# A change to a kernel

A Trainium2 kernel in raw Bass. Each change is traced through the code before it is run; then its result is given, and at the end why.

## The inputs

From the reference program:

~~~python
D_MODEL = 1024
BATCH = 1
SEQ = 256
DEPTH = 1
GRID_W = 64
CTX_LEN = 256
D_MIX = D_MODEL
RET_DIM = 64
RET_WIDTH = D_MIX // 2
RET_HEADS = RET_WIDTH // RET_DIM
RWKV_DIM = 64
RWKV_WIDTH = D_MIX - RET_WIDTH
RWKV_HEADS = RWKV_WIDTH // RWKV_DIM
DECAY_LORA = 64
ICLR_LORA = 64
GATE_LORA = 128
CHUNK = 128
CONV_W = 3
N_EXPERTS = 16
EC_CAPACITY = 2
D_EXPERT = D_MODEL
ROPE_BASE = 10000.0
NORM_EPS = 1e-6
RWKV_GN_EPS = 64e-5
RET_COLS = 5 * RET_WIDTH
RWKV_SPLITS = (RWKV_WIDTH, RWKV_WIDTH, RWKV_WIDTH, DECAY_LORA, DECAY_LORA, ICLR_LORA, GATE_LORA, GATE_LORA)
RWKV_COLS = sum(RWKV_SPLITS)
D_IN = RET_COLS + RWKV_COLS
DEPTH_2 = 2
HEAD_DIM = 64
N_MIXERS = 4
GROUP_WIDTH = D_MODEL // N_MIXERS
N_HEADS = GROUP_WIDTH // HEAD_DIM
ROPE_THETA = 10000.0
EPS = 1e-6
Q_BLOCK = 128
NEG_INF = -1e30
NSA_CMP_LEN = 32
NSA_CMP_STRIDE = 16
NSA_SLC_LEN = 64
NSA_TOP_N = 16
NSA_WINDOW = 512
NSA_FORCED_LOCAL = 2
DIFF_HALF = HEAD_DIM // 2
MLSTM_CHUNK = 64
MLSTM_CONV = 4
def setup_inputs(seed=0):
    out = dict(first_inputs(seed))
    for name, value in second_inputs(seed + 1).items():
        if name != "x":
            out[name + "_2"] = value
    return out
def setup_inputs(seed=0):
    import zlib
    import numpy as np
    out = dict(_drawn_inputs(seed))
    spreads = {}
    factors = {'rwkv_lnx_b': 5.495,
     'diff_norm_2': 5.199,
     'mlstm_conv_b_2': 4.265,
     'mlstm_norm_2': 7.881,
     'norm_ffn_2': 3.16,
     'nsa_cmp_pos_2': 3.262}
    for name, (base, spread) in spreads.items():
        noise = np.random.default_rng([zlib.crc32(name.encode()), seed]).standard_normal(out[name].shape)
        drawn = base * np.exp(spread * noise) if base else spread * noise
        out[name] = jnp.asarray(drawn.astype(out[name].dtype))
    for name, factor in factors.items():
        out[name] = (out[name] * factor).astype(out[name].dtype)
    return out
~~~

## The kernel

This version passes the check below. Parts that the changes do not touch are left out, as marked.

~~~python
from contextlib import ExitStack
import numpy as np
import concourse.bass as bass
from concourse import mybir
ALU = mybir.AluOpType
ACT = mybir.ActivationFunctionType
AX = mybir.AxisListType.X
F32 = mybir.dt.float32
P = 128
D = 1024
T = 256
KT = D // P
# ... lines 13 to 34 left out
FCH = 6
for _l in range(2):
    STREAM += [("w_in_2", 7 * _l + i) for i in range(7)] + [("w_out_2", 2 * _l + i) for i in range(2)]
    for _i in range(FCH):
        STREAM += [("w_gate_2", FCH * _l + _i), ("w_up_2", FCH * _l + _i)]
    STREAM += [("w_down_2", FCH * _l + _i) for _i in range(FCH)]
class Arena:
    def __init__(self, nc, words):
        self.t = nc.alloc_sbuf_tensor("arena", [P, words], F32)
# ... lines 44 to 61 left out
class WeightStream:
# ... lines 63 to 85 left out
        self.before = [max((m for m in range(n) if place[m] == place[n]), default=-1) for n in range(len(STREAM))]
        self.count = [place[:n + 1].count(place[n]) for n in range(len(STREAM))]
    def slot(self, n):
        at = self.place[n]
        return self.ring[:, at, :] if at < NB else self.extra[:, at - NB, :]
    def load_to(self, sp, end):
        for n in range(self.loaded, min(end, len(STREAM))):
# ... lines 93 to 95 left out
            sp.dma_start(self.slot(n), self.arrays[name][i]).then_inc(self.landed[self.place[n]], 16)
# ... lines 97 to 100 left out
    def await_landed(self, engine, n):
        engine.wait_ge(self.landed[self.place[n]], 16 * self.count[n])
    def take(self, pe):
# ... lines 104 to 106 left out
        return self.slot(n).rearrange("p (k n) -> p k n", n=512)
# ... lines 108 to 128 left out
def modulate_and_norm(nc, K):
    A, W = K.A, K.W
# ... lines 131 to 135 left out
    part = A.temp(2, 512)
# ... lines 137 to 145 left out
    with nc.cleanup_on_exit():
# ... lines 147 to 153 left out
        with nc.Block() as block:
# ... lines 155 to 174 left out
            def _(pe):
# ... lines 176 to 184 left out
                def combine(c):
# ... lines 186 to 188 left out
                    for b in range(4):
                        last = nc.tensor.matmul(K.ps[:, 2 + c % 2, 2 * b:2 * b + 2], part[:, c % 2, P * b:P * b + P], K.sel,
# ... lines 191 to 216 left out
            def _(act):
                def keep_part(c):
# ... lines 219 to 221 left out
                    nc.scalar.activation(part[:, c % 2, :], K.ps[:, c % 2, :], ACT.Copy).then_inc(part_kept, 1)
# ... lines 223 to 294 left out
def project_and_retain(nc, K):
    A, W = K.A, K.W
# ... lines 297 to 311 left out
    parts = {0: ((0, 0, T, 0), (1, P, T, T)), 1: ((0, 0, P, 0), (1, 0, T, P))}
# ... lines 313 to 321 left out
    with nc.cleanup_on_exit():
# ... lines 323 to 330 left out
        with nc.Block() as block:
# ... lines 332 to 344 left out
            def _(pe):
                slot = [-1, None]
                def product(job, bank):
                    s, kind, b, dst, how = job
                    fresh = s != slot[0]
                    if fresh:
                        slot[0], slot[1] = s, W.take(pe)
                    w = slot[1]
# ... lines 353 to 394 left out
                def outputs(b):
# ... lines 396 to 400 left out
                    for d in range(2):
                        y = K.ps[:, 4 + b % 2, T * d:T * d + T]
                        nc.tensor.matmul(y, state[:, d, b, :], q_dec[:, d, b, :], start=True, stop=False, skip_group_check=True)
                        for i in range(2):
                            for t, t0, t1, at in parts[d]:
# ... lines 406 to 573 left out
def project_and_prepare(nc, K):
    A, W = K.A, K.W
    NS = T // C
    K.rwkv_low = A.low
    K.w0, K.w2, K.a2 = A.keep(H), A.keep(512), A.keep(512)
    K.g2 = A.keep(2, 512)
    K.vecs = A.keep(4, 4)
    K.dup_vecs = A.keep(2, H)
    K.masks = A.keep(6, C)
    K.pair_masks = A.keep(2, 2 * C)
    K.reset = A.keep(2, T)
    K.stateT = A.keep(H, HD)
    K.twice = A.keep(P)
    K.fold = K.twice[:, 0:HD]
    K.gn_eps = A.keep(1)
    K.dup_low = A.low
    da, dbk, tot = K.da, K.dbk, K.tot = A.keep(H, T), A.keep(H, NS, 2 * C), A.keep(4, H)
    K.dr = K.prod = None
# ... lines 592 to 604 left out
    with nc.cleanup_on_exit():
# ... lines 606 to 610 left out
        doubled, sums_ready, exp_ready, scaled, dve_step = (K.sem(n) for n in (
            "doubled", "sums_ready", "exp_ready", "scaled", "dve_step"))
        early_in, late_in, cleared, folded = (K.sem(n) for n in ("early_landed", "late_landed", "cleared", "folded"))
        with nc.Block() as block:
# ... lines 615 to 632 left out
            def _(pe):
                slot = [None]
                def job(n):
                    kind, b, dst, tap = jobs[n]
                    if n % 4 == 0:
                        slot[0] = W.take(pe)
                    if n >= 2:
                        pe.wait_ge(convolved, n - 1)
                    w, bank = slot[0], K.ps[:, n % 2, :]
# ... lines 642 to 719 left out
            def _(act):
# ... lines 721 to 735 left out
                for p in range(4):
                    act.wait_ge(sums_ready, p + 1)
# ... lines 738 to 742 left out
            def _(dve):
# ... lines 744 to 756 left out
                def sums(p):
# ... lines 758 to 775 left out
                    nc.vector.tensor_tensor(i[hi], e[hi], g[hi], ALU.add).then_inc(sums_ready, 1)
# ... lines 777 to 817 left out
def rwkv_prepare_stage(nc, K, s):
# ... lines 819 to 821 left out
    K.dup_low = A.low
    K.da = A.keep(H, T)
    K.dbk = A.keep(H, NS, 2 * C)
    K.dr = A.keep(H, T) if lat else None
    K.prod = A.keep(4, T) if lat else None
    K.tot = A.keep(4, H)
# ... lines 828 to 840 left out
    with nc.cleanup_on_exit():
# ... lines 842 to 847 left out
        sums_ready, exp_ready, scaled, dve_step = (K.sem(f"s{s}_{n}") for n in
                                                   ("sums_ready", "exp_ready", "scaled", "dve_step"))
        if lat:
            gl_ready = K.sem(f"s{s}_gl_ready")
        with nc.Block() as block:
# ... lines 853 to 913 left out
            def _(act):
# ... lines 915 to 929 left out
                for p in range(4):
                    act.wait_ge(sums_ready, p + 1)
# ... lines 932 to 940 left out
            def _(dve):
                link = chain(dve, dve_step)
                lo, hi = half
                def sums(p):
# ... lines 945 to 962 left out
                    nc.vector.tensor_tensor(i[hi], e[hi], g[hi], ALU.add).then_inc(sums_ready, 1)
# ... lines 964 to 1000 left out
def rwkv_chunks_stage(nc, K, s):
# ... lines 1002 to 1004 left out
        K.y = A.temp(H, T)
# ... lines 1006 to 1034 left out
    banks, before, holder, turn = [], [], {}, 0
# ... lines 1036 to 1047 left out
    with nc.cleanup_on_exit():
        made = K.sem(f"c{s}_made")
# ... lines 1050 to 1055 left out
        with nc.Block() as block:
            @block.tensor
            def _(pe):
                def chunk(step, d):
                    c = step if d == 0 else NS - 1 - step
# ... lines 1061 to 1071 left out
                def prepare(i, name):
# ... lines 1073 to 1115 left out
                    last.then_inc(made, 1)
# ... lines 1117 to 1151 left out
            def _(act):
                for what, i, name in order:
                    par = i % 2
                    if what == "prepare":
# ... lines 1156 to 1158 left out
                        act.wait_ge(made, n + 1)
# ... lines 1160 to 1197 left out
            def _(pool):
                link = chain(pool, inv_step)
                for i in range(NS):
# ... lines 1201 to 1211 left out
                    for m in range(LEVELS):
                        before_v = at[i, f"v{m - 2}1"] if m >= 2 else at[i - 1, f"v{LEVELS - 1 - m}1"] if i else -1
                        if before_v >= 0:
                            pool.wait_ge(made, before_v + 1)
                        nc.gpsimd.tensor_tensor(heads(lm[:, m % 2]), l, mask(m), ALU.mult).then_inc(lm_ready, 1)
            @block.vector
            def _(dve):
                link = chain(dve, dve_step)
                for what, i, name in order:
                    par = i % 2
                    if what == "prepare":
# ... lines 1223 to 1225 left out
                        dve.wait_ge(made, n + 1)
# ... lines 1227 to 1264 left out
    K.A.high = K.below_latent_v
    rwkv_chunks_stage(nc, K, LAT)
def rwkv_output(nc, K):
# ... lines 1268 to 1273 left out
    part = lambda ap, n: ap[:, 2 * n:2 * n + 2]
    bank = lambda n: K.ps[:, n, :].rearrange("p (h t) -> p h t", t=T)
    half = (slice(0, HD), slice(HD, P))
    with nc.cleanup_on_exit():
# ... lines 1278 to 1282 left out
        with nc.Block() as block:
            @block.tensor
            def _(pe):
                for n in range(4):
                    nc.tensor.matmul(bank(n), K.head_ones, part(y, n), start=True, stop=True).then_inc(mean_made, 1)
# ... lines 1288 to 1329 left out
            def _(act):
                for n in range(4):
                    act.wait_ge(centred, n + 1)
                    nc.scalar.activation(part(sq, n), part(y, n), ACT.Square).then_inc(squared, 1)
# ... lines 1334 to 1337 left out
            def _(dve):
                link = chain(dve, dve_step)
                for n in range(4):
                    dve.wait_ge(mean_made, n + 1)
                    nc.vector.scalar_tensor_tensor(part(y, n), bank(n), -1.0 / HD, part(y, n), ALU.mult,
# ... lines 1343 to 1371 left out
def mixers_out(nc, K):
    A, W = K.A, K.W
    K.x = A.keep(TT, D)
    K.gt2 = A.keep(D)
    K.base = A.low
    K.h2 = A.keep(TT, D)
# ... lines 1378 to 1380 left out
    part = A.temp(2, 512)
# ... lines 1382 to 1386 left out
    with nc.cleanup_on_exit():
# ... lines 1388 to 1392 left out
        with nc.Block() as block:
# ... lines 1394 to 1404 left out
            def _(pe):
# ... lines 1406 to 1414 left out
                def combine(m):
                    pe.wait_ge(part_kept, m + 1)
                    nc.tensor.matmul(K.ps[:, mod_bank[m], :], K.sel[:, 1:2].broadcast_to([P, P]), part[:, m % 2, :],
# ... lines 1418 to 1437 left out
            def _(act):
                act.wait_ge(small, 96)
                nc.scalar.activation(cT, cT, ACT.Silu).then_inc(silued, 1)
                def keep_part(m):
# ... lines 1442 to 1444 left out
                    nc.scalar.activation(part[:, m % 2, :], K.ps[:, mod_bank[m], :], ACT.Copy).then_inc(part_kept, 1)
# ... lines 1446 to 1504 left out
def route_and_experts(nc, K):
    A, W = K.A, K.W
# ... lines 1507 to 1510 left out
    W.extra = A.temp(NX, SLOT)
# ... lines 1512 to 1520 left out
    gu, parts = A.view(A.high, (512,)), A.view(A.high + 512, (2, 512))
# ... lines 1522 to 1534 left out
    K.x_ready, K.place_free = (x_ready, {1: 1, 0: 2}), (y_made, NE + 1)
# ... lines 1536 to 1540 left out
    def tensor(pe):
        def gather(part):
            cols = slice(256 * part, 256 * part + 256)
            for d in range(KT):
                n = KT * part + d
# ... lines 1546 to 1560 left out
        def scatter(e):
# ... lines 1562 to 1564 left out
            for t in (1, 0):
                for n in range(2):
                    last = nc.tensor.matmul(K.ps[:, 2 * t + n, :], scatter_to[:, e, P * t:P * t + P],
                                            parts[:, n, :], start=(e == 0), stop=(e == NE - 1))
# ... lines 1569 to 1635 left out
    def scalar(act):
        def keep_gathered(part):
            for d in range(KT):
                act.wait_ge(gathered, KT * part + d + 1)
                nc.scalar.activation(xsT[:, d, 256 * part:256 * part + 256], K.ps[:, d % 4, 0:256],
# ... lines 1641 to 1653 left out
        for e in range(NE):
# ... lines 1655 to 1670 left out
            for n in range(2):
                last = nc.scalar.activation(parts[:, n, :], K.ps[:, 6 + n, :], ACT.Copy)
# ... lines 1673 to 1752 left out
def mixing(nc, K, layer):
    A, W = K.A, K.W
# ... lines 1755 to 1762 left out
    gain = K.gains[:, 2 * layer, :]
# ... lines 1764 to 1776 left out
    part, negm = A.temp(256), A.temp(2, 4)
# ... lines 1778 to 1780 left out
    lam_init = 0.8 - 0.6 * float(np.exp(-0.3 * layer))
# ... lines 1782 to 1821 left out
    rest_in = [(bias, dram["attn_bias"]), (conv, dram["mlstm_conv_2"][layer]),
               (lam, dram["diff_lambda_2"][layer].partition_broadcast(P)),
               (gate_b, dram["mlstm_gate_b_2"][layer].partition_broadcast(P)), (pos, dram["nsa_cmp_pos_2"][layer]),
               (cmp_w, dram["nsa_cmp_w_2"][layer]), (cmp_bias, dram["cmp_bias"]), (cmp_on, dram["cmp_on"]),
               (wqk, dram["mlstm_wqk_2"][layer]), (tri, dram["tri"]),
               (sub_g, dram["diff_norm_2"][layer].partition_broadcast(P)),
               (head_g, dram["mlstm_norm_2"][layer].partition_broadcast(P))]
    rope_landed, rest_landed, x_ready = K.sem("rope_landed"), K.sem("rest_landed"), K.sem("x_ready")
    K.x_ready = (x_ready, {0: 1, 1: 2})
    squared, ms_ready, xrooted, h_ready, t_made, t_kept, t_scaled = (K.sem(n) for n in (
        "squared", "ms_ready", "xrooted", "h_ready", "t_made", "t_kept", "t_scaled"))
    made, took = K.sem("made"), {"act": K.sem("act_took"), "dve": K.sem("dve_took")}
    once, rotated = layer + 1, K.sem("rotated")
    blocks_ready, conv_ready, uc_ready, ss_ready, rooted, o_ready = (K.shared(n) for n in (
        "blocks_ready", "conv_ready", "uc_ready", "ss_ready", "o_rooted", "o_ready"))
    f_abs, f_exp, f_ln, lf_ready, lam_ready, lam_exp, gates_ready, co_ready = (K.shared(n) for n in (
# ... lines 1838 to 1840 left out
    d_ready = K.shared("d_ready")
# ... lines 1842 to 1851 left out
    def tensor(pe):
        slot = [-1, None]
# ... lines 1854 to 1862 left out
        def job(n, bank):
            s, kind, b, width, dst = jobs[n]
            first = s != slot[0]
            if first:
                slot[0], slot[1] = s, W.take(pe)
            w = slot[1]
# ... lines 1869 to 1883 left out
        def item(name):
# ... lines 1885 to 1925 left out
            else:
                g = int(name[1])
                pe.wait_ge(o_taken, {0: 10, 3: NU}.get(g, NU))
                if g in (1, 2):
                    pe.wait_ge(o_ready, once)
# ... lines 1931 to 1934 left out
            last.then_inc(made, 1)
# ... lines 1936 to 2042 left out
    def scalar(act):
        def item(name):
# ... lines 2045 to 2048 left out
            act.wait_ge(made, n + 1)
# ... lines 2050 to 2076 left out
                last = nc.scalar.activation(em[:, t, :], negm[:, t, :], ACT.Exp)
            last.then_inc(expd, 1)
        def keep(u):
            kind, t, i = units[u]
            act.wait_ge(turned, u + 1)
            if u >= 2:
                act.wait_ge(pv_made, u - 1)
            if kind == "cmp":
                last = nc.scalar.activation(probsT[0:16, u % 2, 0:4, :], K.ps[0:16, 2, :]
                                            .rearrange("p (n q) -> p n q", q=P), ACT.Copy)
            else:
                count = maps(u) * (t + 1)
                for first in range(0, count, 4):
                    some = min(4, count - first)
                    last = nc.scalar.activation(probsT[:, u % 2, first:first + some, :],
                                                K.ps[:, 2 + first // 4, 0:P * some].rearrange("p (n q) -> p n q", q=P), ACT.Copy)
            last.then_inc(pt_kept, 1)
        def norm(place, t):
            act.wait_ge(x_in, x_at[t])
            nc.scalar.activation(h[:, t, :], K.x[:, t, :], ACT.Square, accum_out=sums[:, t:t + 1]).then_inc(squared, 1)
            act.wait_ge(ms_ready, place + 1)
            nc.scalar.activation(xroot[:, t:t + 1], ms[:, t:t + 1], ACT.Sqrt).then_inc(xrooted, 1)
        def keep_turned(place, t):
            act.wait_ge(t_made, 2 * place + 2)
            for k in range(4):
                last = nc.scalar.activation(hT[:, 4 + k, P * t:P * t + P], K.ps[:, 5 - 2 * place, P * k:P * k + P], ACT.Copy,
                                            scale=gain[:, 4 + k:5 + k])
            last.then_inc(t_kept, 1)
        norm(0, 1)
        keep_turned(0, 1)
        norm(1, 0)
        keep_turned(1, 0)
        for name in before_units:
            item(name)
        act.wait_ge(lam_ready, once)
        nc.scalar.activation(lsum, lsum, ACT.Exp).then_inc(lam_exp, 1)
        act.wait_ge(f_abs, once)
        nc.scalar.activation(fa, fa, ACT.Exp, scale=-1.0).then_inc(f_exp, 1)
        exps(0)
        for u in range(NU):
            keep(u)
            if u + 1 < NU:
                exps(u + 1)
            for name in fills[u]:
                item(name)
            if u == 4:
                act.wait_ge(took["act"], ordinal[at["j15"]])
                nc.scalar.activation(gates, ztok[:, :, 128:140], ACT.Sigmoid).then_inc(gates_ready, 1)
                nc.scalar.activation(ztok[:, :, 768:1024], ztok[:, :, 768:1024], ACT.Sigmoid).then_inc(co_ready, 1)
                act.wait_ge(conv_ready, once)
                nc.scalar.activation(uc, uc, ACT.Silu).then_inc(uc_ready, 1)
                act.wait_ge(f_exp, once)
                nc.scalar.activation(fa, fa, ACT.Ln, bias=K.ones[:, 0:1]).then_inc(f_ln, 1)
        act.wait_ge(ss_ready, once)
# ... lines 2131 to 2137 stand in the diff
            n = at[name]
            wide = [P, 2, T]
            dve.wait_ge(made, n + 1)
            t = turned_x[:, rot_count[name] % 2, :].rearrange("p (b t) -> p b t", b=2)
            nc.vector.tensor_tensor(t, K.ps[:, banks[n][0], :].rearrange("p (b t) -> p b t", b=2),
                                    sin.unsqueeze(1).broadcast_to(wide), ALU.mult).then_inc(took["dve"], 1)
            link(nc.vector.tensor_tensor(dst, src, cos.unsqueeze(1).broadcast_to(wide), ALU.mult))
            dve.wait_ge(took["dve"], ordinal[n])
            nc.vector.tensor_tensor(dst, dst, t, ALU.add).then_inc(rotated, 1)
        def maxima(u):
            kind, t, i = units[u]
            n = keys(u)
            dve.wait_ge(scored, u + 1)
            if u >= 2:
                dve.wait_ge(turned, u - 1)
            s = scores[:, u % 2, :, 0:n]
            src = K.ps[:, 0:2, :].rearrange("p a (b t) -> p (a b) t", t=T)
            if kind == "cmp":
                link(nc.vector.memset(s[:, :, 15:16], NEG))
                s, src, m = s[:, :, 0:15], src[:, :, 0:15], cmp_bias[:, t, 0:15]
                n = 15
            else:
                src, m = src[:, :, 0:n], bias[:, 1 if kind == "dil" else 0, t, 0:n]
            nc.vector.scalar_tensor_tensor(s, src, scale.get(kind, 1.0), m.unsqueeze(1).broadcast_to([P, 4, n]),
                                           ALU.mult, ALU.add).then_inc(scores_kept, 1)
            dve.wait_ge(scores_kept, u + 1)
            top_of = nmax[:, u % 2, 0:4]
            if kind == "mlstm":
                link(nc.vector.tensor_reduce(top_of, s, AX, ALU.max, negate=True))
                link(nc.vector.tensor_scalar(top_of, top_of, 0.0, None, ALU.min))
                nc.vector.tensor_tensor(negm[:, t, :].rearrange("p (b a) -> p b a", a=2),
                                        top_of.rearrange("p (a b) -> p b a", a=2),
                                        fsum[:, t, :].rearrange("p (b a) -> p b a", a=2), ALU.subtract).then_inc(maxed, 1)
            else:
                nc.vector.tensor_reduce(top_of, s, AX, ALU.max, negate=True).then_inc(maxed, 1)
        def weigh(u):
            kind, t, i = units[u]
            n = keys(u)
            dve.wait_ge(expd, u + 1)
            s = scores[:, u % 2]
            zz = z[:, u % 2]
            in_order = lambda ap: ap.rearrange("p (b a) -> p a b", a=2)
            if kind == "cmp":
                link(nc.vector.tensor_tensor(s[:, :, 0:16], s[:, :, 0:16], cmp_on[:, t, :].unsqueeze(1)
                                             .broadcast_to([P, 4, 16]), ALU.mult))
                link(nc.vector.tensor_reduce(zz, s[:, :, 0:16], AX, ALU.add))
                nc.vector.tensor_scalar(zz, zz, 1e-30, None, ALU.max).then_inc(p_ready, 1)
                dve.wait_ge(p_ready, u + 1)
                link(nc.vector.reciprocal(zz, zz))
                link(nc.vector.tensor_copy(in_order(coef[:, u % 2, :]), zz.rearrange("p (a b) -> p a b", a=2)))
            elif kind == "diff":
                link(nc.vector.reciprocal(zz, zz))
                link(nc.vector.tensor_scalar(zz[:, 2:4], zz[:, 2:4], nlam[:, 0:1], None, ALU.mult))
                for b in range(2):
# ... lines 2192 to 2197 left out
            elif kind == "mlstm":
                name = f"qk{t}"
                dve.wait_ge(made, at[name] + 1)
# ... lines 2201 to 2209 left out
        def output(u):
# ... lines 2211 to 2224 left out
            elif kind in ("slc", "win"):
                link(nc.vector.tensor_tensor(by_head(part), src, by_coef, ALU.mult))
                nc.vector.tensor_tensor(dst, dst, by_head(part), ALU.add).then_inc(o_taken, 1)
# ... lines 2228 to 2278 left out
        scale_turned(1, 0)
        dve.wait_ge(rest_landed, 16 * len(rest_in))
        lambdas()
        rotate("bq")
        rotate("bk")
        forget_gates()
        dve.wait_ge(lam_exp, once)
        link(nc.vector.tensor_tensor(nlam, lsum[:, 1:2], lsum[:, 0:1], ALU.subtract))
        link(nc.vector.tensor_scalar(nlam, nlam, -lam_init, None, ALU.add))
        maxima(0)
        for u in range(NU):
            weigh(u)
            if u + 1 < NU:
                maxima(u + 1)
            if u:
                output(u - 1)
            if u == 0:
                convolve()
            if u == 1:
                cut_blocks()
            for name in fills[u]:
                if name in turns:
                    rotate(name)
                if name == "f":
                    dve.wait_ge(made, at["f"] + 1)
                    nc.vector.tensor_copy(fsum, K.ps[:, banks[at["f"]][0], 0:8]
                                          .rearrange("p (t h) -> p t h", h=4)).then_inc(took["dve"], 1)
                    dve.wait_ge(took["dve"], ordinal[at["f"]])
                    nc.vector.tensor_tensor(igate, igate, fsum, ALU.subtract).then_inc(d_ready, 1)
            if u == 5:
                dve.wait_ge(f_ln, once)
                nc.vector.tensor_tensor(f, f, fa, ALU.subtract).then_inc(lf_ready, 1)
                dve.wait_ge(co_ready, once)
                link(nc.vector.tensor_tensor(ztok[:, :, 768:1024], ztok[:, :, 768:1024],
                                             head_g.unsqueeze(1).broadcast_to([P, TT, 256]), ALU.mult))
        output(NU - 1)
        link(nc.vector.scalar_tensor_tensor(em, den, -1.0, em, ALU.mult, ALU.max))
        link(nc.vector.tensor_tensor(den, den, em, ALU.max))
        link(nc.vector.reciprocal(den, den))
        for t in range(TT):
            heads = by_head(o[:, t, 512:768])
            link(nc.vector.tensor_tensor(heads, heads, den[:, t, :].unsqueeze(2).broadcast_to([P, 4, HD]), ALU.mult))
            both = o[:, t, 256:768]
            link(nc.vector.tensor_tensor(sq[:, t, :], both, both, ALU.mult))
            link(nc.vector.tensor_reduce(ss[:, t, :], by_head(sq[:, t, :]), AX, ALU.add))
        nc.vector.tensor_scalar(ss, ss, 1.0 / HD, EPS, ALU.mult, ALU.add).then_inc(ss_ready, 1)
        dve.wait_ge(rooted, once)
        link(nc.vector.reciprocal(root, root))
        link(nc.vector.tensor_scalar(root[:, :, 0:4], root[:, :, 0:4], 1.0 - lam_init, None, ALU.mult))
        for t in range(TT):
            both = by_head(o[:, t, 256:768])
            link(nc.vector.tensor_tensor(both, both, root[:, t, :].unsqueeze(2).broadcast_to([P, 8, HD]), ALU.mult))
            heads = by_head(o[:, t, 256:512])
            link(nc.vector.tensor_tensor(heads, heads, sub_g.unsqueeze(1).broadcast_to([P, 4, HD]), ALU.mult))
            ins = nc.vector.tensor_tensor(o[:, t, 512:768], o[:, t, 512:768], ztok[:, t, 768:1024], ALU.mult)
# ... lines 2334 to 2340 stand in the diff
                                    ALU.add).then_inc(x_ready, 1)
    A.high = top
    return sync, tensor, scalar, vector
def feed_forward(nc, K, layer):
    A, W = K.A, K.W
    A.low = K.base
    top = A.high
    last_layer = layer == 1
    hT = A.temp(KT, T)
    gate, up = A.temp(2, 4, 256), A.temp(3, 256)
    first, u2, u3 = A.temp(2, 256), A.temp(2, 256), A.temp(2, 256)
    sums, ms, root = A.temp(4), A.temp(4), A.temp(4)
    hidT, block_sums, hid_sums = A.temp(4, NFT // 2, P), A.temp(2, 4, 1024), A.temp(4, NFT // 2, P)
    h = hid_sums.rearrange("p a b c -> p (a b c)")[:, 0:TT * D].rearrange("p (t d) -> p t d", d=D)
    gain = K.gains[:, 2 * layer + 1, :]
    turned_sums = K.mixT.rearrange("p k t -> p (k t)").rearrange("p (n k t) -> p n k t", n=4, t=P)
    final_gain = K.gt2
    y1, y2, y3 = (gate.rearrange("p a b c -> p (a b c)")[:, 512 * n:512 * n + 512] for n in range(3))
    y4 = gate.rearrange("p a b c -> p (a b c)")[:, 1536:2048]
    final = hT.rearrange("p k t -> p (k t)").rearrange("p (t d) -> p t d", d=D)
    UNITS = 2 * FCH
    pairs = lambda u: min(2, NFT // 2 - 2 * (u // 2)) if u < UNITS else min(2, NFT // 2 - 2 * (u - UNITS))
    START = STREAM.index(("w_gate_2", FCH * layer))
    names = ("m1", "m6", "m5", "m7", "m2", "m4", "m3")
    early = [("m1", 0), ("m1", 1), ("m2", 0), ("m2", 1)]
    steps = early + [(n, u) for u in range(2 * FCH) for n in names if (n, u) not in early]
    step = {s: i + 1 for i, s in enumerate(steps)}
    TAKES = {n: i + 1 for i, n in enumerate(("u2", "u3", "c22", "c21", "c12"))}
    TAIL = 8
    TAIL_ORDER = ("m1", "m6", "m7", "m5", "m4", "m2", "m3")
    x_in, x_at = K.x_ready
    squared, ms_ready, rooted, h_ready, t_made, t_kept, t_scaled = (K.sem(n) for n in (
        "squared", "ms_ready", "rooted", "h_ready", "t_made", "t_kept", "t_scaled"))
    sums_ready, made, took, first_kept = (K.sem(n) for n in (
        "block_sums_ready", "made", "took", "first_kept"))
    gate_opened, gated, hid_opened, hid_ready = (K.sem(n) for n in (
        "gate_opened", "gated", "hid_opened", "hid_ready"))
    y_made, x_ready, dve_step = (K.sem(n) for n in ("y_made", "x_ready", "dve_step"))
    final_in = K.shared("final_gain_landed")
    once, y_kept, ones_sqrt, out_ready = layer + 1, K.shared("y_kept"), K.shared("ones_sqrt"), K.shared("out_ready")
    turned_ready, hid_summed = K.shared("turned_sums_ready"), K.shared("hid_summed")
    K.x_ready, K.place_free = (x_ready, {1: 1, 0: 2}), (y_made, 7)
    def sync(sp):
        W.load_ahead(sp, 3 * FCH)
        if last_layer:
            sp.dma_start(final_gain, K.dram["norm_final_2"].partition_broadcast(P)).then_inc(final_in, 16)
            sp.wait_ge(final_in, 16)
            for n, t in enumerate((1, 0)):
                sp.wait_ge(out_ready, n + 1)
                sp.dma_start(K.out[P * t:P * t + P, :], final[:, t, :]).then_inc(K.out_stored, 16)
            sp.wait_ge(K.out_stored, 32)
    def tensor(pe):
        def product(u, name, w, bank):
            c = u // 2
            pair = w.rearrange("p k (n i f) -> p k n i f", i=2, f=P)
            side = lambda n: block_sums[:, u % 2, n, :].rearrange("p (k n f) -> p k n f", n=2, f=P)
            for n in range(pairs(u)):
                for k in range(4):
                    lhs, rhs = {
                        "m1": lambda: (pair[:, k, n, 0, :], hT[:, k, 0:P]),
                        "m2": lambda: (pair[:, 4 + k, n, 0, :], hT[:, 4 + k, 0:P]),
                        "m3": lambda: (side(3)[:, k, n, :], hT[:, 4 + k, P:T]),
# ... lines 2403 to 2411 left out
            last.then_inc(made, 1)
# ... lines 2413 to 2432 left out
        def unit(u, w):
# ... lines 2434 to 2437 left out
            pe.wait_ge(sums_ready, 4 * u + 2)
            if u == 0:
                pe.wait_ge(t_scaled, 2)
                pe.wait_ge(t_kept, 2)
                pe.wait_ge(turned_ready, 4 * layer + 2)
# ... lines 2443 to 2448 left out
            pe.wait_ge(sums_ready, 4 * u + 3)
            if u == 0:
                pe.wait_ge(turned_ready, 4 * layer + 4)
# ... lines 2452 to 2458 left out
            pe.wait_ge(sums_ready, 4 * u + 4)
            pe.wait_ge(took, 5 * u + TAKES["c22"])
            product(u, "m3", w, a + 2)
        def down(j, name, w):
            s = j // 2
            side = lambda n: block_sums[:, s % 2, n, :].rearrange("p (n d) -> p n d", d=512)[:, j % 2, :]
            part = lambda i, n: w.rearrange("p k n -> p (k n)").rearrange("p (j i n d) -> p j i n d", i=2, n=2, d=512)[:, j % 2, i, n, :]
            lhs, rhs = {
                "m1": lambda: (hidT[:, 0, j, :], part(0, 0)),
                "m2": lambda: (hidT[:, 2, j, :], part(1, 0)),
                "m3": lambda: (hid_sums[:, 3, j, :], part(1, 1)),
# ... lines 2470 to 2476 left out
        for u in range(UNITS):
            unit(u, ws[u] if u < 2 else W.take(pe))
        for j in range(TAIL):
            if j % 2 == 0:
                w = W.take(pe)
                pe.wait_ge(sums_ready, 4 * (UNITS + j // 2) + 4)
            if j == 0:
                pe.wait_ge(gate_opened, FCH)
                pe.wait_ge(took, 5 * (UNITS - 1))
            for n in range(1, 8):
                if j == 0 and n == 4:
                    pe.wait_ge(hid_opened, FCH)
                    pe.wait_ge(took, 5 * UNITS)
                if j % 2 == 0 and n == 3:
                    pe.wait_ge(hid_summed, FCH * layer + j // 2 + 1)
# ... lines 2492 to 2494 left out
                elif j % 2 == 1 and n == 7:
                    last.then_inc(made, 1)
        ws = [W.take(pe) for _ in range(2)]
        pe.wait_ge(sums_ready, 4 * (UNITS + FCH))
        pe.wait_ge(hid_summed, FCH * layer + FCH)
        for name in TAIL_ORDER:
            for j in range(TAIL, NFT // 2):
                last = down(j, name, ws[(j - TAIL) // 2])
                if name == "m1" and j == TAIL:
                    last.then_inc(W.used, 1)
            last.then_inc(y_made, 1)
        pe.wait_ge(y_made, 7)
        nc.tensor.nop().then_inc(W.used, 2)
    def scalar(act):
        def norm(t):
            act.wait_ge(x_in, x_at[t])
            nc.scalar.activation(h[:, t, :], K.x[:, t, :], ACT.Square, accum_out=sums[:, t:t + 1]).then_inc(squared, 1)
            act.wait_ge(ms_ready, t + 1)
            nc.scalar.activation(root[:, t:t + 1], ms[:, t:t + 1], ACT.Sqrt).then_inc(rooted, 1)
        def keep_turned(t):
            act.wait_ge(t_made, 2 * t + 2)
            for k in range(4):
                last = nc.scalar.activation(hT[:, 4 + k, P * t:P * t + P], K.ps[:, 5 + 2 * t, P * k:P * k + P], ACT.Copy,
                                            scale=gain[:, 4 + k:5 + k])
            last.then_inc(t_kept, 1)
        def keep_first(u):
            a, n = 3 * (u % 2), P * pairs(u)
            act.wait_ge(made, step["m1", u])
            if u >= 2:
                act.wait_ge(took, 5 * (u - 2) + TAKES["c21"])
            nc.scalar.activation(first[:, u % 2, 0:n], K.ps[:, a, 0:n], ACT.Copy).then_inc(first_kept, 1)
        norm(0)
        keep_turned(0)
        norm(1)
        keep_first(0)
        keep_first(1)
        keep_turned(1)
        for u in range(UNITS):
            c, a, n = u // 2, 3 * (u % 2), P * pairs(u)
            if u >= 2:
                keep_first(u)
            if u % 2 == 0:
                act.wait_ge(made, step["m2", u])
                if c >= 2:
                    act.wait_ge(hid_opened, c - 1)
                nc.scalar.activation(gate[:, c % 2, 0, 0:n], K.ps[:, a, 0:n], ACT.Silu).then_inc(gate_opened, 1)
                act.wait_ge(took, 5 * u + TAKES["c12"])
                rest = gate[:, c % 2, 1:4, 0:n]
                nc.scalar.activation(rest, rest, ACT.Silu).then_inc(gated, 1)
        act.wait_ge(rooted, 2)
        nc.scalar.activation(root[:, 2:4], K.ones[:, 0:2], ACT.Sqrt).then_inc(ones_sqrt, 1)
        act.wait_ge(y_made, 1)
        act.wait_ge(hid_ready, FCH)
        nc.scalar.activation(y1, K.ps[:, 0, :], ACT.Copy).then_inc(y_kept, 1)
        if last_layer:
            act.wait_ge(ones_sqrt, once)
            for n, t in enumerate((1, 0)):
                act.wait_ge(x_ready, n + 1)
# ... lines 2553 to 2567 stand in the diff
            a11, a21 = w[:, 0:4, 0:pairs(v), 0, :], w[:, 0:4, 0:pairs(v), 1, :]
            a12, a22 = w[:, 4:8, 0:pairs(v), 0, :], w[:, 4:8, 0:pairs(v), 1, :]
            s = [view(to[:, i, :]) for i in range(4)]
            ops = ((s[0], a21, a22, ALU.add), (s[1], s[0], a11, ALU.subtract), (s[2], a11, a21, ALU.subtract),
                   (s[3], a12, s[1], ALU.subtract))
        else:
            view = lambda ap: ap.rearrange("p (n d) -> p n d", d=512)[:, 0:pairs(v), :]
            w = W.slot(slot).rearrange("p (j i n d) -> p j i n d", i=2, n=2, d=512)[:, 0:pairs(v)]
            b11, b12, b21, b22 = w[:, :, 0, 0, :], w[:, :, 0, 1, :], w[:, :, 1, 0, :], w[:, :, 1, 1, :]
            s = [view(to[:, i, :]) for i in range(4)]
# ... lines 2578 to 2590 stand in the diff
            c, a, n = u // 2, 3 * (u % 2), P * pairs(u)
            par = u % 2
            bank = lambda i: K.ps[:, a + i, 0:n]
            to = [gate[:, c % 2, q, 0:n] if par == 0 else up[:, q - 1, 0:n] for q in (1, 2, 3)]
# ... lines 2595 to 2619 stand in the diff
                dve.wait_ge(took, 5 * u + 5)
                at = slice(2 * c, 2 * c + pairs(u))
                split = lambda ap: ap.rearrange("p q (j t) -> p q j t", t=P)
                nc.vector.tensor_tensor(hidT[:, 1:4, at, :], split(gate[:, c % 2, 1:4, 0:n]), split(up[:, :, 0:n]),
                                        ALU.mult).then_inc(hid_ready, 1)
                dve.wait_ge(hid_ready, c + 1)
                dve.wait_ge(hid_opened, c + 1)
                q, s = [hidT[:, i, at, :] for i in range(4)], [hid_sums[:, i, at, :] for i in range(4)]
                link(nc.vector.tensor_tensor(s[0], q[1], q[3], ALU.add))
                link(nc.vector.tensor_tensor(s[1], s[0], q[0], ALU.subtract))
                nc.vector.tensor_tensor(s[2], q[0], q[1], ALU.subtract)
                nc.vector.tensor_tensor(s[3], q[2], s[1], ALU.subtract).then_inc(hid_summed, 1)
        def norm(t):
            dve.wait_ge(squared, t + 1)
            nc.vector.tensor_scalar(ms[:, t:t + 1], sums[:, t:t + 1], 1.0 / D, EPS, ALU.mult, ALU.add).then_inc(ms_ready, 1)
            dve.wait_ge(rooted, t + 1)
            link(nc.vector.reciprocal(root[:, t:t + 1], root[:, t:t + 1]))
            nc.vector.tensor_scalar(h[:, t, :], K.x[:, t, :], root[:, t:t + 1], None, ALU.mult).then_inc(h_ready, 1)
        def scale_turned(t):
            dve.wait_ge(t_made, 2 * t + 1)
            nc.vector.tensor_tensor(hT[:, 0:4, P * t:P * t + P], K.ps[:, 4 + 2 * t, :].rearrange("p (k t) -> p k t", t=P),
                                    gain[:, 0:4].unsqueeze(2).broadcast_to([P, 4, P]), ALU.mult).then_inc(t_scaled, 1)
        norm(0)
        scale_turned(0)
        norm(1)
        scale_turned(1)
        dve.wait_ge(t_scaled, 2)
        dve.wait_ge(t_kept, 2)
        b11, b12, b21, b22 = hT[:, 0:4, 0:P], hT[:, 0:4, P:T], hT[:, 4:8, 0:P], hT[:, 4:8, P:T]
        ts = [turned_sums[:, i] for i in range(4)]
        nc.vector.tensor_tensor(ts[0], b12, b11, ALU.subtract).then_inc(turned_ready, 1)
        dve.wait_ge(turned_ready, 4 * layer + 1)
        nc.vector.tensor_tensor(ts[1], b22, ts[0], ALU.subtract).then_inc(turned_ready, 1)
        nc.vector.tensor_tensor(ts[2], b22, b12, ALU.subtract).then_inc(turned_ready, 1)
        dve.wait_ge(turned_ready, 4 * layer + 2)
# ... lines 2655 to 2663 stand in the diff
        dve.wait_ge(y_kept, once)
        link(nc.vector.tensor_tensor(x[0][0], x[0][0], y1, ALU.add))
        await_y("m6")
        link(nc.vector.tensor_tensor(y2, bank("m6"), y1, ALU.add))
        link(nc.vector.tensor_tensor(x[0][1], x[0][1], y2, ALU.add))
        await_y("m7")
        link(nc.vector.tensor_tensor(y3, bank("m7"), y2, ALU.add))
        link(nc.vector.tensor_tensor(x[1][0], x[1][0], y3, ALU.add))
        link(nc.vector.tensor_tensor(x[1][1], x[1][1], y3, ALU.add))
        await_y("m5")
        link(nc.vector.tensor_tensor(x[0][1], x[0][1], bank("m5"), ALU.add))
        link(nc.vector.tensor_tensor(x[1][1], x[1][1], bank("m5"), ALU.add))
        await_y("m4")
        nc.vector.tensor_tensor(x[1][0], x[1][0], bank("m4"), ALU.subtract).then_inc(x_ready, 1)
        await_y("m2")
        link(nc.vector.tensor_tensor(x[0][0], x[0][0], bank("m2"), ALU.add))
        await_y("m3")
        nc.vector.tensor_tensor(x[0][1], x[0][1], bank("m3"), ALU.add).then_inc(x_ready, 1)
        if last_layer:
            for n, t in enumerate((1, 0)):
                dve.wait_ge(squared, 3 + n)
                nc.vector.tensor_scalar(ms[:, 2 + t:3 + t], sums[:, 2 + t:3 + t], 1.0 / D, EPS, ALU.mult, ALU.add).then_inc(ms_ready, 1)
                dve.wait_ge(rooted, 3 + n)
                link(nc.vector.reciprocal(root[:, 2 + t:3 + t], root[:, 2 + t:3 + t]))
                dve.wait_ge(final_in, 16)
# ... lines 2689 to 2695 stand in the diff
        for part in ((route_and_experts,), (mixing, 0), (feed_forward, 0), (mixing, 1), (feed_forward, 1)):
            K.stage += 1
            parts.append(part[0](nc, K, *part[1:]))
        experts, mixing_0, feed_0, mixing_1, feed_1 = parts
        with nc.Block() as block:
            @block.sync
            def _(sp):
                for part in parts:
# ... lines 2704 to 2710 stand in the diff
                    part[1](pe)
            @block.scalar
            def _(act):
                for part in parts:
# ... lines 2715 to 2725 stand in the diff
    K.A = Arena(nc, 127 * 256)
    K.W = WeightStream(nc, dram)
    K.out_stored = nc.alloc_semaphore("out_stored")
    K.ps = nc.alloc_psum_tensor("psum", [P, 8, 512], F32)
    A = K.A
    K.ident = A.keep(P)
    K.ones = A.keep(P)
    K.head_ones = A.keep(P)
    K.sel = A.keep(2)
    K.mixT = A.keep(KT, T)
    K.glT = A.keep(2, T)
    K.conv = A.keep(16, 3)
    K.gains = K.conv.rearrange("p a b -> p (a b)")[:, 0:4 * KT].rearrange("p (n k) -> p n k", k=KT)
    K.rvT = A.temp(2, 4, T)
    K.below_latent_v = A.high + 4 * T
    K.rT = A.temp(4, T)
    K.rkT = A.temp(4, 2 * T)
    K.wlT = A.temp(2 * T)
    K.alT = A.temp(2 * T)
    K.hT = A.temp(KT, 2 * T)
    for n, stage in enumerate(STAGES):
        K.stage = n + 1
        stage(nc, K)
class Kept:
    stage = 0
    both = {}
    def sem(self, name):
        return self.nc.alloc_semaphore(f"stage{self.stage}_{name}")
    def shared(self, name):
        if name not in self.both:
            self.both[name] = self.nc.alloc_semaphore(f"layers_{name}")
        return self.both[name]
STAGES = [modulate_and_norm, project_and_retain, project_and_prepare, rwkv_context, rwkv_latent, rwkv_output, mixers_out, experts_and_layers]
def slots(w, width=512):
    k, n = w.shape
    pad = -n % width
    if pad:
        w = np.concatenate([w, np.zeros((k, pad), w.dtype)], 1)
    m = (n + pad) // width
    return np.ascontiguousarray(w.reshape(k // P, P, m, width).transpose(2, 1, 0, 3)).reshape(m, P, -1)
def layout(i):
    a = {}
    f = {k: np.asarray(v) for k, v in i.items()}
    a["x"], a["ctx"] = f["x"][0], f["ctx"][0]
    a["cT"] = np.concatenate([f["c_ctx"].reshape(KT, P).T, f["c"][0].reshape(KT, P).T], 1)
    a["ident"] = np.eye(P, dtype=np.float32)
    a["b_mod"] = f["b_mod"]
    a["norm_gains"] = f["norm_gains"][0]
    a["norm_gain_columns"] = f["norm_gains"][0, 0].reshape(KT, P).T
    a["w_mod"] = slots(f["w_mod"][0])
    wi = f["w_in"][0]
    at = np.cumsum([0, 512, 512, 512, 64, 64, 64, 128, 128])
    piece = lambda w, n: w[..., at[n]:at[n + 1]]
    rw = wi[:, 2560:]
# ... lines 2780 to 2795 left out
    second = [second_layout(f, layer) for layer in range(2)]
# ... lines 2797 to 2805 left out
def second_layout(f, layer):
    w = f["w_in_2"][layer]
# ... lines 2808 to 2814 left out
    cmp_w = f["nsa_cmp_w_2"][layer].reshape(2, 2, 16, HD, HD).transpose(1, 3, 0, 2, 4).reshape(P, 2, 16, HD)
    cmp_pos = f["nsa_cmp_pos_2"][layer].reshape(2, 2, 16, HD).transpose(1, 3, 0, 2).reshape(P, 2, 16)
    conv = np.concatenate([f["mlstm_conv_w_2"][layer], f["mlstm_conv_b_2"][layer][None]], 0)
    wqk = np.stack([f["mlstm_wq_2"][layer], f["mlstm_wk_2"][layer]]).reshape(2, 2, 2, HD, HD)
    half = NFT // 2
    paired = lambda w: w.reshape(w.shape[0], 2, half, P).transpose(0, 2, 1, 3).reshape(w.shape[0], FF)
    down = f["w_down_2"][layer].reshape(2, half, P, D).transpose(1, 0, 2, 3).reshape(FF, D)
    down = np.concatenate([down, np.zeros((2 * P, D), w.dtype)]).reshape(FCH, 4, P, D)
    return {
        "w_in_2": slots(np.concatenate(columns, 1)),
        "w_out_2": slots(f["w_out_2"][layer]),
        "w_gate_2": slots(paired(f["w_gate_2"][layer])),
        "w_up_2": slots(paired(f["w_up_2"][layer])),
# ... lines 2828 to 2832 left out
        "mlstm_gate_b_2": f["mlstm_gate_b_2"][layer].reshape(8),
        "diff_lambda_2": f["diff_lambda_2"][layer].reshape(P),
        "diff_norm_2": f["diff_norm_2"][layer],
        "mlstm_norm_2": f["mlstm_norm_2"][layer],
    }
def tables():
# ... lines 2839 to 2876 left out
    times = sum(((back >= 0) & (back <= window) & (back % step == 0)).astype(int)
                for window, step in ((128, 1), (512, 4), (2048, 16)))
# ... lines 2879 to 2897 left out
~~~

## The check

Each version is built for the chip and then run in the instruction-level simulator with its race detector on. The run must end, and the outputs must be finite and agree with the reference within bounds. A version can fail by a data race, a semaphore race, a deadlock, NaN or inf, wrong values, a read of memory that it has not written, or a refusal by the build. The simulator fills memory that was never written with NaN and refuses most reads of bytes that still belong to an earlier tile.

## Change 1, to the kernel above

~~~diff
--- before.py
+++ after.py
@@ -2131,7 +2131,7 @@
         nc.scalar.activation(root, ss, ACT.Sqrt).then_inc(rooted, 1)
         for name in after_units:
             item(name)
-    def vector(dve, meanwhile):
+    def vector(dve):
         link = chain(dve, dve_step)
         def rotate(name):
             src, dst, _, cos, sin = turns[name]
@@ -2334,7 +2334,6 @@
             if t == 0:
                 link(ins)
         ins.then_inc(o_ready, 1)
-        meanwhile(dve)
         for t in range(TT):
             dve.wait_ge(out_made, t + 1)
             nc.vector.tensor_tensor(K.x[:, t, :], K.x[:, t, :], K.ps[:, 2 * t:2 * t + 2, :].rearrange("p a b -> p (a b)"),
@@ -2553,15 +2552,13 @@
                 nc.scalar.activation(final[:, t, :], K.x[:, t, :], ACT.Square, accum_out=sums[:, 2 + t:3 + t]).then_inc(squared, 1)
                 act.wait_ge(ms_ready, 3 + n)
                 nc.scalar.activation(root[:, 2 + t:3 + t], ms[:, 2 + t:3 + t], ACT.Sqrt).then_inc(rooted, 1)
-    def block_sum(dve, v, n):
-        if v >= UNITS + FCH:
-            return
+    def block_sum(pool, v, n):
         slot = START + v
         to = block_sums[:, v % 2]
         if n == 0:
-            W.await_landed(dve, slot)
+            W.await_landed(pool, slot)
             if v >= 2:
-                dve.wait_ge(made, 7 * (v - 1) if v <= UNITS + 1 else 7 * UNITS + v - UNITS - 1)
+                pool.wait_ge(made, 7 * (v - 1) if v <= UNITS + 1 else 7 * UNITS + v - UNITS - 1)
         if v < UNITS:
             view = lambda ap: ap.rearrange("p (k n f) -> p k n f", n=2, f=P)[:, :, 0:pairs(v), :]
             w = W.slot(slot).rearrange("p (k n i f) -> p k n i f", n=2, i=2, f=P)
@@ -2578,13 +2575,14 @@
             ops = ((s[0], b12, b11, ALU.subtract), (s[1], b22, s[0], ALU.subtract), (s[2], b22, b12, ALU.subtract),
                    (s[3], s[1], b21, ALU.subtract))
         if n in (1, 3):
-            dve.wait_ge(sums_ready, 4 * v + (1 if n == 1 else 2))
+            pool.wait_ge(sums_ready, 4 * v + (1 if n == 1 else 2))
         out, x, y, op = ops[n]
-        nc.vector.tensor_tensor(out, x, y, op).then_inc(sums_ready, 1)
-    def early_sums(dve):
-        for v in range(2):
+        nc.gpsimd.tensor_tensor(out, x, y, op).then_inc(sums_ready, 1)
+    def gpsimd(pool):
+        pool.wait_ge(K.shared("o_ready"), layer + 1)
+        for v in range(UNITS + FCH):
             for n in range(4):
-                block_sum(dve, v, n)
+                block_sum(pool, v, n)
     def vector(dve):
         link = chain(dve, dve_step)
         def unit(u):
@@ -2595,25 +2593,17 @@
             dve.wait_ge(first_kept, u + 1)
             dve.wait_ge(made, step["m6", u])
             nc.vector.tensor_tensor(u2[:, par, 0:n], bank(1), first[:, par, 0:n], ALU.add).then_inc(took, 1)
-            if u:
-                block_sum(dve, u + 1, 0)
             dve.wait_ge(made, step["m7", u])
             nc.vector.tensor_tensor(u3[:, par, 0:n], bank(1), first[:, par, 0:n], ALU.add).then_inc(took, 1)
             dve.wait_ge(took, 5 * u + TAKES["u3"])
             nc.vector.tensor_tensor(to[2], bank(2), u3[:, par, 0:n], ALU.add).then_inc(took, 1)
-            if u:
-                block_sum(dve, u + 1, 1)
             if par:
                 dve.wait_ge(made, step["m2", u])
                 dve.wait_ge(gated, c + 1)
                 opened = hidT[:, 0, 2 * c:2 * c + pairs(u), :].rearrange("p j t -> p (j t)")
                 nc.vector.tensor_tensor(opened, bank(0), gate[:, c % 2, 0, 0:n], ALU.mult).then_inc(hid_opened, 1)
-            if u:
-                block_sum(dve, u + 1, 2)
             dve.wait_ge(made, step["m4", u])
             nc.vector.tensor_tensor(to[1], bank(1), first[:, par, 0:n], ALU.add).then_inc(took, 1)
-            if u:
-                block_sum(dve, u + 1, 3)
             dve.wait_ge(made, step["m3", u])
             nc.vector.tensor_tensor(to[0], bank(2), u2[:, par, 0:n], ALU.add).then_inc(took, 1)
             if par:
@@ -2655,9 +2645,6 @@
         nc.vector.tensor_tensor(ts[3], b21, ts[1], ALU.subtract).then_inc(turned_ready, 1)
         for u in range(UNITS):
             unit(u)
-        for v in range(UNITS + 1, UNITS + FCH):
-            for n in range(4):
-                block_sum(dve, v, n)
         x = [[K.x[:, t, 512 * n:512 * n + 512] for n in range(2)] for t in range(TT)]
         bank = lambda name: K.ps[:, int(name[1]) - 1, :]
         await_y = lambda name: dve.wait_ge(y_made, TAIL_ORDER.index(name) + 1)
@@ -2689,7 +2676,7 @@
                 nc.vector.scalar_tensor_tensor(final[:, t, :], K.x[:, t, :], root[:, 2 + t:3 + t], final_gain,
                                                ALU.mult, ALU.mult).then_inc(out_ready, 1)
     A.high = top
-    return sync, tensor, scalar, vector, early_sums
+    return sync, tensor, scalar, vector, gpsimd
 def experts_and_layers(nc, K):
     with nc.cleanup_on_exit():
         parts, K.both = [], {}
@@ -2704,7 +2691,8 @@
                     part[0](sp)
             @block.gpsimd
             def _(pool):
-                pass
+                feed_0[4](pool)
+                feed_1[4](pool)
             @block.tensor
             def _(pe):
                 for part in parts:
@@ -2715,11 +2703,8 @@
                     part[2](act)
             @block.vector
             def _(dve):
-                experts[3](dve)
-                mixing_0[3](dve, feed_0[4])
-                feed_0[3](dve)
-                mixing_1[3](dve, feed_1[4])
-                feed_1[3](dve)
+                for part in parts:
+                    part[3](dve)
 def first_and_second_block(nc, dram, out):
     K = Kept()
     K.nc, K.dram, K.out = nc, dram, out
~~~

### Trace

1. The diff, in order:
 - Mixing `vector` loses the `meanwhile` parameter, and its call after `o_ready` goes.
 - `block_sum` takes `pool`. Its early return for v >= UNITS + FCH goes, its waits move to the pool queue, and its op becomes `nc.gpsimd.tensor_tensor`. It touches `block_sums[:, v % 2]`, the weight slots, `landed`, `made` and `sums_ready`.
 - `early_sums` becomes `gpsimd`, which waits for `o_ready` and runs v = 0..17.
 - `unit` loses four `block_sum(dve, u + 1, n)` calls, and the tail loop v = 13..17 goes.
 - The return tuple and the gpsimd and vector blocks are rewired.

2. Engine legality. The operands are the float32 `block_sums` and the weight slots, all SBUF, and no PSUM is touched. The Trainium skill's GPSIMD page forbids PSUM and allows an elementwise `tensor_tensor`, with each core on its own 16 partitions. All reads and writes share their partitions, so the cross-core stale-read warning does not bite. `s[0]` to `s[1]` also has a wait on 4v+1. This closes.

3. Is `o_ready` the right semaphore and value? Mixing does `K.shared("o_ready")` and `ins.then_inc(o_ready, 1)` once per layer, on the last output multiply. `K.shared` returns the same object by name while `K.both` lives. Layer 0 waits for 1 and layer 1 for 2. The earlier `meanwhile` call stood just after that increment, so v = 0 and 1 write the arena from the same point. For layer 1, `o_ready` 2 comes from a DVE stream that has already passed feed_0, whose matmuls were awaited through `y_made`. This closes.

4. Counts of `sums_ready`. Before op n=1 only s0 can have brought it to 4v+1. Before op n=3 the wait is 4v+2, and it needs s1. The issued ops are s0, s1, s2, and the Trainium skill calls the GPSIMD queue strict FIFO per core, with completion joined over the cores. The increments therefore arrive in issue order. There is a single incrementing engine, and the total is 4 * 18 = 72 = 4 * (UNITS + FCH), which is what PE awaits. The missing early return is harmless, since v stops at 17.

5. Deadlock? The pool waits only for `o_ready`, `landed`, `made` and its own sums. For v=2 it wants made 7, and PE reaches 7 with the sums of v = 0 and 1. For v=13 it wants 7 * 12 = 84, all the units. For v=14 it wants 85, and for v=17 it wants 88. The tail adds one `made` for j = 1, 3, 5, 7, giving 88. No cycle.

6. Reuse of the `block_sums` halves. Writer v overwrites the half read by unit v-2. The wait is `7 * (v - 1)`. Does that count cover all of unit v-2? `steps` puts `early = [("m1", 0), ("m1", 1), ("m2", 0), ("m2", 1)]` first, then the rest in the order m1, m6, m5, m7, m2, m4, m3. The numbers are m1,0=1; m1,1=2; m2,0=3; m2,1=4; m6,0=5; m5,0=6; m7,0=7; m4,0=8; m3,0=9. Unit 1 goes on with m6=10, m5=11, m7=12, m4=13, m3=14. Unit 2 ends at 21.

7. v=3 waits for 14, and unit 1 ends at 14: covered. v=4 waits for 21, the end of unit 2: covered. v=12 waits for 77, the end of unit 10: covered. v=2 waits for 7, but unit 0 ends at 9, so m4,0 and m3,0 are outside the wait.

8. Does either of those two read `block_sums`? The printed entry is `"m3": lambda: (side(3)[:, k, n, :], hT[:, 4 + k, P:T])`, with `side` on `block_sums[:, u % 2, n, :]`. For u=0 that is `block_sums[:, 0, 3]`. For v=2, `to = block_sums[:, 0]` and op n=3 writes `s[3]`, the same bytes. The reader is step 9 and the writer is admitted at 7.

9. What ordered them before? In unit 1 DVE executed `dve.wait_ge(made, step["m6", u])`, that is made >= 10, before `block_sum(dve, 2, 0)`. That wait stands on the DVE queue and does not cover the pool queue.

10. Could another pool wait close it? `await_landed` of slot START+2 waits on a weight DMA. The slot places are in lines left out. Its load needs an earlier occupant of that place to be released, and the printed lines do not tie that to m3,0: PE takes two weights at once before unit 0, and the stream loads ahead. The wait for `sums_ready` >= 10 before n=3 counts the pool's own s0 and s1. Nothing printed ties it to PE after made 7.

11. Timing. m3,0 also has to wait for `took` at c22, which needs DVE's u3 after made 7, then one more add. The pool meanwhile has three 1024-element ops before n=3. The read may well finish first in time, but no semaphore says so. The engines have independent queues, so the two accesses are unordered. If the write came first, m3,0 would use the sums of the wrong weight.

12. The other parts s0, s1 and s2 of v=2: the products between m1 and m3 that use sides are in partly omitted lines. m4,0 at step 8 might use one, but the finding does not need it.

13. Weight slot release. PE awaits `sums_ready` 4u+4 before m3 of each unit, and 72 before the last products. The slot reads by the pool therefore precede any release PE makes after those waits. Some of PE's increments of `W.used` are in lines left out, and the PE side is unchanged.

14. Waits removed from DVE. `u2`, `u3`, `gate`, `up` and `hidT` keep their `made`, `gated`, `first_kept` and `hid_ready` waits, and y2, y3 and the x updates keep `await_y`. The final writes into `hT` follow `x_ready`. No DVE access leaned on the block sum waits.

15. Weighing. Engine legality, counts, progress and tail reuse hold. One pair stands open on every schedule in terms of ordering: the pool's s3 write for v=2 against PE's m3 read for unit 0, in both layers. A race detector that goes by semaphores should report it before any value is compared. The remaining doubt lies in the hidden slot placement and in the favourable timing.

Verdict before the run: it fails with a data race (chance of passing: 21 in 100).

### Result

The version failed with a data race.

~~~text
RaceCondition: Single-core race (core 0)
WRITE(arena) without proper synchronization with prior op READ(arena) which is PE instruction #5416, but this WRITE is only synchronized with PE instructions through #5407.
Prior Instruction I-9168 :  PE Matmult wait:S[stage11_took]>=3 out=[dt.float32@psum_set+1024:[[4096, 128], [1, 128]]] in=[dt.float32@arena_set+31616:[[32512, 128], [1, 128]], dt.float32@arena_set+15348:[[32512, 128], [1, 128]]] start_tensor_calc=False stop_tensor_calc=False tile_size=(128, 128) tile_position=(0, 0) 
Current Instruction I-6854 :  PL TensorTensor wait:S[stage11_block_sums_ready]>=10 out=[dt.float32@arena_set+15348:[[32512, 128], [1, 1024]]] in=[dt.float32@weight_ring_set+18432:[[20480, 128], [256, 8], [1, 128]], dt.float32@arena_set+13300:[[32512, 128], [1, 1024]]] op=AluOpType.subtract  update:S[stage11_block_sums_ready]++1
~~~

## Trying a fix

Step 8 already found this. The write I-6854, waiting for `stage11_block_sums_ready` >= 10, is the op n=3 of v=2; the read I-9168, PE #5416, waits for `took` >= 3 and belongs to m3 of unit 0. Both touch arena+15348, and made 7 reaches only PE #5407.

~~~diff
--- before.py
+++ after.py
@@ -2559,5 +2559,5 @@
             W.await_landed(pool, slot)
             if v >= 2:
-                pool.wait_ge(made, 7 * (v - 1) if v <= UNITS + 1 else 7 * UNITS + v - UNITS - 1)
+                pool.wait_ge(made, step["m3", v - 2] if v <= UNITS + 1 else 7 * UNITS + v - UNITS - 1)
         if v < UNITS:
             view = lambda ap: ap.rearrange("p (k n f) -> p k n f", n=2, f=P)[:, :, 0:pairs(v), :]
~~~

For v=2 the wait becomes 9, the end of m3 of unit 0; for v=3..13 it stays 14..84, and the tail keeps 85..88. PE reaches 9 with the sums of v = 0 and 1 alone, and DVE's `took` no longer needs a block sum, so no cycle appears. The remaining risk is a second fault hidden by the first, in the left-out weight release or in layer 1; the unchanged PE waits make that unlikely. Chance of passing: 87 in 100.

The patched version passed the check.

The run reports no race in either layer, and the wait for 9 causes no deadlock; the patched version was not run on a chip. One clause of the try is too broad: DVE's `took` still needs block sums indirectly, because it waits for `made` of products that read them. What has gone is every block sum on the DVE queue, and there is still no cycle, since `took` of unit 0 needs no sum later than those of v = 0 and 1. The patch cures the fault and keeps the sums on Pool. At v=2, s0 to s2 now wait for m3 of unit 0 too, though only s3 was reported. A wait just before n=3 is another place, untested.

## Why change 1 failed

The rule is that engines run in parallel and only a semaphore orders one against another; it comes from the Trainium skill's architecture page. Before the change, the DVE queue carried a wait for m6 of unit 1 ahead of the sums for v=2, so the release formula's shortfall did no harm. The move to Pool left that cover behind. A chip has the same hole; corrupted sums there are possible but not run.

The trace in hindsight. The trace's verdict was right. Steps 6 to 9 decided it: made 7 against m3 of unit 0 at 9, the shared bytes `block_sums[:, 0, 3]`, and the DVE wait for 10 that did not move to Pool. These steps hold.

The result settles the doubt of step 10: the landing of the weight slot did not order the write after the read. Steps 10 and 13 rested partly on left-out lines (slot places, increments of `W.used`), and step 12 left m4's operand open; the reported pair needs none of them. The claim in step 15 that layer 1 has the same hole follows from the code but no failing run reached it, since the message names stage11; the patched version passed in both layers. The favourable timing in step 11 stays unmeasured.

To carry over. When buffer-filling work moves from one engine's queue to another, list the waits that stood before it on the old queue. Then recount its own release wait at the first trips, where an irregular step order can break a formula such as 7*(v-1).
